# A change to a kernel

A Trainium2 kernel in raw Bass. Each change is traced through the code before it is run; then its result is given, and at the end why.

## The inputs

From the reference program:

~~~python
D_MODEL = 1024
BATCH = 1
SEQ = 256
DEPTH = 4
GRID_W = 64
CTX_LEN = 256
N_MIXERS = 3
N_HEADS = 16
HEAD_DIM = D_MODEL // N_HEADS
WIN_H = 8
WIN_W = 16
CONV_W = 3
POOL_WINDOWS = (2, 4, 8, 16)
N_POOL_GROUPS = len(POOL_WINDOWS)
POOL_GC = D_MODEL // N_POOL_GROUPS
D_FF = ((8 * D_MODEL // 3 + 255) // 256) * 256
N_MOD = 6
EPS = 1e-6
N_LAYERS_A = (DEPTH + 2) // 3
N_LAYERS_B = (DEPTH + 1) // 3
N_LAYERS_C = DEPTH // 3
kernel_name = "hybrid_natten_shortconv_pool_dit"
_drawn_inputs = setup_inputs
def setup_inputs(seed: int = 0) -> dict:
    key = jax.random.key(seed)
    ks = jax.random.split(key, 20)
    D, F = D_MODEL, D_FF
    f32 = jnp.float32
    def nrm(k, shape, s):
        return jax.random.normal(k, shape, f32) * s
    return {
        "x": nrm(ks[0], (BATCH, SEQ, D), 1.0),
        "c": nrm(ks[1], (BATCH, D), 1.0),
        "ctx": nrm(ks[2], (BATCH, CTX_LEN, D), 1.0),
        "c_ctx": nrm(ks[3], (D,), 1.0),
        "adaln_w": nrm(ks[4], (DEPTH, D, N_MOD * D), 0.5 * D ** -0.5),
        "adaln_b": nrm(ks[5], (DEPTH, N_MOD * D), 0.02),
        "norm_mix_g": 1.0 + nrm(ks[6], (DEPTH, D), 0.05),
        "norm_ffn_g": 1.0 + nrm(ks[7], (DEPTH, D), 0.05),
        "ffn_w1": nrm(ks[8], (DEPTH, D, F), D ** -0.5),
        "ffn_w3": nrm(ks[9], (DEPTH, D, F), D ** -0.5),
        "ffn_w2": nrm(ks[10], (DEPTH, F, D), F ** -0.5),
        "na_w_qkv": nrm(ks[11], (N_LAYERS_A, D, 3 * D), D ** -0.5),
        "na_w_o": nrm(ks[12], (N_LAYERS_A, D, D), D ** -0.5),
        "na_rpb": nrm(ks[13], (N_LAYERS_A, N_HEADS, 2 * WIN_H - 1, 2 * WIN_W - 1), 0.2),
        "sc_w_in": nrm(ks[14], (N_LAYERS_B, D, 3 * D), D ** -0.5),
        "sc_conv_w": nrm(ks[15], (N_LAYERS_B, CONV_W, D), CONV_W ** -0.5),
        "sc_w_out": nrm(ks[16], (N_LAYERS_B, D, D), D ** -0.5),
        "pool_w": nrm(ks[17], (N_LAYERS_C, N_POOL_GROUPS, POOL_GC, POOL_GC), POOL_GC ** -0.5),
        "pool_scale": 1.0 + nrm(ks[18], (N_LAYERS_C, D), 0.1),
        "final_g": 1.0 + nrm(ks[19], (D,), 0.05),
    }
def setup_inputs(seed=0):
    import zlib
    import numpy as np
    out = dict(_drawn_inputs(seed))
    spreads = {}
    factors = {'na_rpb': 8.0}
    for name, (base, spread) in spreads.items():
        noise = np.random.default_rng([zlib.crc32(name.encode()), seed]).standard_normal(out[name].shape)
        drawn = base * np.exp(spread * noise) if base else spread * noise
        out[name] = __import__('jax').numpy.asarray(drawn.astype(out[name].dtype))
    for name, factor in factors.items():
        out[name] = (out[name] * factor).astype(out[name].dtype)
    return out
~~~

## The kernel

This version passes the check below. Parts that the changes do not touch are left out, as marked.

~~~python
from contextlib import ExitStack
from typing import NamedTuple
import numpy as np
import concourse.bass as bass
from concourse import mybir
F32 = mybir.dt.float32
F32R = mybir.dt.float32r
ALU = mybir.AluOpType
ACT = mybir.ActivationFunctionType
AXX = mybir.AxisListType.X
P = 128
EPS = 1e-6
GRID_W = 64
WIN_W = 16
CONV_W = 3
POOL_WINDOWS = (2, 4, 8, 16)
N_MOD = 6
BIG = 3.0e38
UC = 256
AC = 512
PAD = 8
# ... lines 22 to 36 left out
    total = ph.units // 2
    cuts = sorted({0, min(ph.ada_iters, total), total - 1, total})
# ... lines 39 to 47 left out
    phases = []
    counts = {"unit": 0, "ada": 0, "chunk": 0}
    groups = N_MOD * kt * P // AC
    def add(name, layer, units, slabs, tokens, ada_iters=0, ada_layer=0, ada_group=0, chunks=0, **kw):
# ... lines 52 to 59 left out
    for layer in range(depth):
        kind = layer % 3
        last = layer == depth - 1
# ... lines 63 to 75 left out
        nxt = 0 if last else 1
# ... lines 77 to 79 left out
        add("up", layer, tiles[0], kt, tok, per[0], layer + 1, 0, tiles[0] // 2, fresh=True)
        add("down", layer, 2 * wide, tiles[0] // 2, tok, per[1], layer + 1, per[0])
        add("up", layer, tiles[1], kt, tok, per[2], layer + 1, per[0] + per[1], tiles[1] // 2,
            tile0=tiles[0])
        add("down", layer, 2 * wide, tiles[1] // 2, tok, tile0=tiles[0])
    return phases
def build(nc, x, c, ctx, c_ctx, adaln_w, adaln_b, norm_mix_g, norm_ffn_g, ffn_w1, ffn_w3, ffn_w2,
          na_w_qkv, na_w_o, na_rpb, sc_w_in, sc_conv_w, sc_w_out, pool_w, pool_scale, final_g, out):
    _, SEQ, D = x.shape
    CTX = ctx.shape[1]
    DEPTH = adaln_w.shape[0]
    FF = ffn_w1.shape[2]
    HEADS, DR, DC = na_rpb.shape[1:]
    KT = D // P
    TOK = SEQ + CTX
    ROWS = SEQ // GRID_W
    HD = D // HEADS
    SCALE = float(HD) ** -0.5
    FT = FF // P
    NC = N_MOD * KT
    AG = AC // P
    assert (SEQ, CTX, HD, DEPTH, DR // 2 + 1) == (256, 256, 64, 4, 8) and ROWS <= 8 and FF % UC == 0
    phases = plan(KT, FT, DEPTH, TOK, SEQ)
# ... lines 103 to 107 left out
    def new(name, shape, dt=F32):
        t = at(name, shape, dt, place[0])
        place[0] += (int(np.prod(shape)) * 4 + 63) // 64 * 64
        return t
    xT = new("xT", [KT, TOK])
    hhi = new("hhi", [KT, TOK], F32R)
    hlo_at = place[0]
    hlo = new("hlo", [KT, TOK], F32R)
    raw = new("raw", [2, 8, UC])
    whi = new("whi", [2, 8, UC], F32R)
    wlo = new("wlo", [2, 8, UC], F32R)
# ... lines 119 to 130 left out
    PW = SEQ + 2 * PAD
    hp = at("hp", [KT * 2, PW], F32, u_at)
    pw = at("pw", [3, 2, 4, PW], F32, u_at + KT * 2 * PW * 4)
    fin = at("fin", [KT, SEQ], F32, u_at)
    fout = at("fout", [SEQ // P, D], F32, u_at + KT * SEQ * 4)
    PG = 2 * D // AC
    apro = [at(f"apro{g}", [KT, AC], F32, u_at + g * KT * AC * 4) for g in range(PG - 1)]
# ... lines 138 to 150 stand in the diff
    stage = at("stage", [3, P], F32, work_at)
    arow = at("arow", [2, AC], F32, work_at + 2 * TOK * 4)
    braw = new("braw", [2, 2, ROWS * GRID_W])
    biasm = new("biasm", [2, 2, ROWS * GRID_W])
    ones = new("ones", [P])
# ... lines 156 to 158 left out
    ratio = new("ratio", [len(POOL_WINDOWS), 2 * PAD])
    vecs = new("vecs", [3 * P])
    sc = new("sc", [KT, 2])
    modv = new("modv", [2, 2, NC])
# ... lines 163 to 168 stand in the diff
    rinv = new("rinv", [8])
    assert place[0] <= nc.sbuf_usable_end, place[0]
    pair = [nc.alloc_psum_tensor(f"pair{p}", [P, 2, 512], F32) for p in range(2)]
    sbank = [pair[0][:, 0, :], pair[0][:, 1, :], pair[1][:, 0, :], pair[1][:, 1, :]]
    ptb = [nc.alloc_psum_tensor(f"ptb{p}", [P, 512], F32) for p in range(2)]
    adap = nc.alloc_psum_tensor("adap", [P, 512], F32)
    ssp = nc.alloc_psum_tensor("ssp", [P, 512], F32)
    obank = [adap, ssp]
    psP = [pair[p][:, :, :] for p in range(2)]
    V_B = 0
    V_GM = DEPTH * NC
    V_GF = V_GM + DEPTH * KT
    V_CW = V_GF + DEPTH * KT
    V_PS = V_CW + CONV_W * KT
    V_FG = V_PS + KT
# ... lines 184 to 202 left out
    def sem(name):
        return nc.alloc_semaphore(name)
    raw_in = [sem("raw_in0"), sem("raw_in1")]
    ada_in = [sem("ada_in0"), sem("ada_in1")]
    hi_done, lo_done, pe_done = sem("hi_done"), sem("lo_done"), sem("pe_done")
    drained = [sem("drained0"), sem("drained1")]
    ada_ops, ada_reduced = sem("ada_ops"), sem("ada_reduced")
    gs_ready, tb_ready, uhi_done, u_done = sem("gs_ready"), sem("tb_ready"), sem("uhi_done"), sem("u_done")
# ... lines 211 to 216 stand in the diff
    tr_done, pt_done, pv_done, ri_done, o_done = (sem("tr_done"), sem("pt_done"), sem("pv_done"),
                                                  sem("ri_done"), sem("o_done"))
    ot_done, ot_hi, ot_free = sem("ot_done"), sem("ot_hi"), sem("ot_free")
    bias_in = [sem("bias_in0"), sem("bias_in1")]
    bias_ready = sem("bias_ready")
    small_in, x_in = sem("small_in"), [sem("x_in0"), sem("x_in1")]
    apro_in = [sem(f"apro_in{g}") for g in range(PG)]
    arow_done, arow_out = sem("arow_done"), sem("arow_out")
    pool_c, consts = sem("pool_chain"), sem("consts")
    vt_done, vecs_done, silu_done, apro_done = sem("vt_done"), sem("vecs_done"), sem("silu_done"), sem("apro_done")
    xtr_done, x_init = sem("xtr_done"), sem("x_init")
    pads_ready, sums_ready = sem("pads_ready"), sem("sums_ready")
    fin_tr, fin_ev, stored = sem("fin_tr"), sem("fin_ev"), sem("stored")
    def norm_tokens(r):
        return SEQ if r >= 2 * DEPTH - 1 else TOK
# ... lines 232 to 237 left out
    def width(qt):
        return TOK if qt < SEQ // P else CTX
    def finals(ph):
        return ph.name in ("wo", "scout", "pool") or (ph.name == "down" and ph.tile0 > 0)
    def norm_of(ph):
# ... lines 243 to 250 stand in the diff
        return slice(s * SEQ, (s + 1) * SEQ)
    def ada_src(layer, group, half):
        v = adaln_w[layer].rearrange("(k p) n -> p k n", p=P)
        return v[:, 4 * half:4 * half + 4, bass.ds(group * AC, AC)]
    def weight_src(ph, i, par):
# ... lines 256 to 258 left out
        if ph.name in "qkv":
# ... lines 260 to 273 left out
        k0 = ph.tile0 + par * ph.slabs
        return ffn_w2[ph.layer].rearrange(rows, p=P)[:, k0:k0 + ph.slabs, bass.ds(i * UC, UC)]
    def window_sums(g, eng, link):
        src, lo, hi, step, k = hp[:, 4 * g:4 * g + 4, :], 0, PW, 1, 0
        ins = None
        while 2 * step <= POOL_WINDOWS[g]:
            if ins:
                link(ins)
            dst = pw[:, 2 if g == len(POOL_WINDOWS) - 1 else g % 2, k % 2, :, :]
# ... lines 283 to 288 left out
    with nc.Block() as block:
        @block.sync
        def _(sp):
# ... lines 292 to 326 left out
            for k, ph in enumerate(phases):
                nxt = following.get(k)
# ... lines 329 to 345 left out
        def _(pool):
            links = [0]
            def link(ins):
                links[0] += 1
                ins.then_inc(pool_c, 1)
                pool.wait_ge(pool_c, links[0])
            link(nc.gpsimd.memset(ident[:, :], 0.0))
            nc.gpsimd.affine_select(out=ident[:, :], in_=ident[:, :], compare_op=ALU.not_equal, fill=1.0,
                                    base=0, pattern=[[-1, P]], channel_multiplier=1).then_inc(consts, 1)
            nc.gpsimd.memset(ones[:, :], 1.0).then_inc(consts, 1)
            nc.gpsimd.memset(epst[:, :], EPS).then_inc(consts, 1)
            pool.wait_ge(consts, 3)
            link(nc.gpsimd.memset(flip[:, :], 0.0))
            for p0 in range(0, P, GRID_W):
                m = flip[p0:p0 + GRID_W, :]
                ins = nc.gpsimd.affine_select(out=m, in_=m, compare_op=ALU.not_equal, fill=1.0,
                                              base=-(p0 + GRID_W - 1), pattern=[[1, P]], channel_multiplier=1)
# ... lines 363 to 366 left out
            for p0 in range(0, P, GRID_W):
                m = mask[p0:p0 + GRID_W, 0:GRID_W - WIN_W]
                link(nc.gpsimd.affine_select(out=m, in_=m, compare_op=ALU.is_ge, fill=-BIG,
                                             base=hw - (GRID_W - 1), pattern=[[1, GRID_W - WIN_W]],
                                             channel_multiplier=1))
                m = mask[p0:p0 + GRID_W, WIN_W:GRID_W]
                link(nc.gpsimd.affine_select(out=m, in_=m, compare_op=ALU.is_ge, fill=-BIG,
                                             base=GRID_W - 1 + hw - 1 - WIN_W,
                                             pattern=[[-1, GRID_W - WIN_W]], channel_multiplier=-1))
            for g, win in enumerate(POOL_WINDOWS):
                hw = win // 2
                for e in range(hw):
                    nc.gpsimd.memset(ratio[:, g, e:e + 1], win / (e + hw))
                for e in range(1, hw):
                    nc.gpsimd.memset(ratio[:, g, 2 * PAD - e:2 * PAD - e + 1], win / (e + hw))
# ... lines 382 to 388 stand in the diff
                J, B = JOBS[layer], JBASE[layer]
                def masks(j, start):
                    for par in range(2):
# ... lines 392 to 396 left out
                        nc.gpsimd.tensor_tensor(
                            biasm[:, par, :, :].rearrange("p q (r c) -> p (q r) c", c=GRID_W),
                            braw[:, par, :, :].rearrange("p q (r c) -> p (q r) c", c=GRID_W),
                            wide_mask, ALU.add).then_inc(bias_ready, 1)
# ... lines 401 to 406 left out
        def _(pe):
            mm, tp = nc.tensor.matmul, nc.tensor.transpose
            def reduce_ada(ph, i):
                a = i * 2 + (ph.ada_unit0 + 1)
                pe.wait_ge(ada_ops, a * 8 + 8)
                for s in range(2):
                    for t in range(AG):
                        col = (i + ph.ada_group) * AG + (s * NC + t)
# ... lines 415 to 422 stand in the diff
                if ph.name == "scout":
# ... lines 424 to 444 stand in the diff
                        t = slice(tt * P, (tt + 1) * P)
                        o = out[:, tt // 2, tt % 2 * UC:(tt % 2 + 1) * UC]
                        for kt in range(ph.slabs):
                            mm(o, hhi[:, kt, t], whi[:, par, kt, :], start=kt == 0, stop=False)
                            mm(o, hlo[:, kt, t], whi[:, par, kt, :], start=False, stop=False)
                            ins = mm(o, hhi[:, kt, t], wlo[:, par, kt, :], start=False,
                                     stop=kt == ph.slabs - 1)
                        if reduced and tt == 0:
                            reduce_ada(*reduced)
                    ins.then_inc(pe_done, 1)
                    return
# ... lines 456 to 483 stand in the diff
                NJ = J * KT
                last_v = [p for p in phases if p.name == "v" and p.layer == layer][0]
                uses = (last_v.unit0 + last_v.units) // 2
                keep_warm(6)
                pe.wait_ge(drained[0], uses)
                pe.wait_ge(drained[1], uses)
# ... lines 490 to 506 left out
                def values(t):
# ... lines 508 to 515 left out
                    c0 = (2 * j + p) * HD
# ... lines 517 to 575 left out
            for kt in range(KT // 2, KT):
                turn_x(kt)
            first_ada(1)
# ... lines 579 to 585 stand in the diff
            owed = None
            for ph in phases:
# ... lines 588 to 602 stand in the diff
                    reduce_ada(*owed)
                    owed = None
# ... lines 605 to 617 stand in the diff
        @block.scalar
        def _(act):
            go = nc.scalar.activation
            def split_hi(ph, i, par):
                n = i * 2 + (ph.unit0 + par)
                act.wait_ge(raw_in[par], (i + (ph.unit0 // 2 + 1)) * 16)
                if not (isinstance(i, int) and n < 2):
                    act.wait_ge(pe_done, n - 1)
                go(whi[:, par, 0:ph.slabs, :], raw[:, par, 0:ph.slabs, :], ACT.Copy).then_inc(hi_done, 1)
            def square(r, i, m, n):
# ... lines 628 to 635 stand in the diff
                nn = i * 2 + (ph.unit0 + par)
                src = pair[par][:, :, 0:n]
                if ph.name in ("q", "k"):
                    act.wait_ge(pe_done, nn + 1)
                    if ph.name == "k":
                        go(kT[:, bass.ds(u * 2, 2), 0:n], src, ACT.Copy).then_inc(drained[par], 1)
                        return
                    for m in range(2):
                        first = pair[par][:, m, GRID_W - 1:GRID_W]
                        turned = bass.AP(first.tensor, first.offset,
                                         [list(first.ap[0]), [GRID_W, n // GRID_W], [-1, GRID_W]])
                        ins = go(qT[:, u * 2 + m, 0:n].rearrange("p (r c) -> p r c", c=GRID_W), turned,
                                 ACT.Copy, scale=SCALE)
                    ins.then_inc(drained[par], 1)
                elif ph.name == "v":
                    act.wait_ge(pe_done, nn + 1)
                    go(vt[:, :, bass.ds(u * UC, UC)],
                       pair[par][:, :, :].rearrange("p a (b c) -> p (a b) c", c=UC), ACT.Copy)\
                        .then_inc(drained[par], 1)
                elif ph.name == "up" and par == 0:
                    act.wait_ge(pe_done, nn + 1)
                    act.wait_ge(drained[1], i + ph.unit0 // 2)
                    go(gs[:, :, 0:n], src, ACT.Silu).then_inc(drained[par], 1)
                elif ph.name == "conv" and par == 0:
                    act.wait_ge(pe_done, nn + 1)
                    act.wait_ge(drained[1], i + ph.unit0 // 2)
                    go(gs[:, :, 0:n], src, ACT.Copy).then_inc(drained[par], 1)
            def chunk_hi(dst, n, ready, count):
                act.wait_ge(ready, count)
# ... lines 665 to 691 stand in the diff
                def exps(j, idx, start):
                    _, qt = job(layer, idx)
                    w = width(qt)
# ... lines 695 to 700 left out
                    go(prob[:, idx % 4, 0:w], sbank[idx % 4][:, TOK - w:TOK], ACT.Exp,
                       bias=nmx[:, idx:idx + 1], accum_out=rsum[:, idx:idx + 1]).then_inc(p_done, 1)
# ... lines 703 to 733 left out
            go(vecs[:, 0:V_END], ptb[0][:, 0:V_END], ACT.Copy).then_inc(vecs_done, 1)
# ... lines 735 to 737 left out
            def copy_rows(g):
                act.wait_ge(apro_done, g + 1)
                if g >= 2:
                    act.wait_ge(arow_out, g - 1)
# ... lines 742 to 766 stand in the diff
                            if ph.name == "up" and par == 1:
                                chunk_hi(uhi[:, bass.ds(i * 2, 2), 0:ph.tokens], ph.tokens,
                                         drained[1], i + (ph.unit0 // 2 + 1))
                            if ph.name == "gateb":
# ... lines 771 to 777 stand in the diff
                                else:
                                    continue
                                r = norm_of(ph)
                                act.wait_ge(xt_done, q + pair_base(r) + 1)
                                square(r, q, 0, ph.tokens)
                                act.wait_ge(drained[par], i + (ph.unit0 // 2 + 1))
                                square(r, q, 1, ph.tokens)
                    iterate(act, first, count, body)
                if ph.name == "v":
# ... lines 787 to 794 stand in the diff
            for t in range(SEQ // P):
                act.wait_ge(fin_tr, t + 1)
                for b in range(2):
                    go(fout[:, t, b * 512:(b + 1) * 512], sbank[2 * t + b], ACT.Copy).then_inc(fin_ev, 1)
        @block.vector
        def _(dve):
            links = [0]
            def link(ins):
                links[0] += 1
                ins.then_inc(chain_s, 1)
                dve.wait_ge(chain_s, links[0])
            tt, ts, stt = nc.vector.tensor_tensor, nc.vector.tensor_scalar, nc.vector.scalar_tensor_tensor
            def split_lo(ph, i, par):
                n = i * 2 + (ph.unit0 + par)
                dve.wait_ge(hi_done, n + 1)
                tt(wlo[:, par, 0:ph.slabs, :], raw[:, par, 0:ph.slabs, :],
                   whi[:, par, 0:ph.slabs, :].bitcast(F32), ALU.subtract).then_inc(lo_done, 1)
            def ada(ph, i, par):
                a = i * 2 + (ph.ada_unit0 + par)
                dve.wait_ge(ada_in[par], (i + (ph.ada_unit0 // 2 + 1)) * 16)
                if par == 0 and not (isinstance(i, int) and a < 2):
                    dve.wait_ge(ada_reduced, i + ph.ada_unit0 // 2)
# ... lines 817 to 828 left out
            def take_mod(layer, part0, part1, extra=None):
                c0, c1 = part0 * KT, part1 * KT
                for s in range(2):
                    ins = tt(modv[:, layer % 2, s, c0:c1], adap[:, s * NC + c0:s * NC + c1],
                             vecs[:, V_B + layer * NC + c0:V_B + layer * NC + c1], ALU.add)
                link(ins)
            def chunk_lo(chunk, hi, lo, n):
                dve.wait_ge(uhi_done, chunk + 1)
                tt(lo, tb[:, :, 0:n], hi.bitcast(F32), ALU.subtract).then_inc(u_done, 1)
            def residual(ph, i, par, q, last_sum):
                part = 5 if ph.name == "down" else 2
                for m in range(2):
                    for s in range(ph.tokens // SEQ):
                        xa = xT[:, q * 2 + m, cols(s)]
                        if ph.name == "pool":
                            gate = pgate[:, s, bass.ds(q * 2 + m, 1)]
                        else:
                            gate = modv[:, ph.layer % 2, s, bass.ds(q * 2 + (part * KT + m), 1)]
                        ins = stt(out=xa, in0=pair[par][:, m, cols(s)], scalar=gate, in1=xa,
                                  op0=ALU.mult, op1=ALU.add)
# ... lines 849 to 854 stand in the diff
                    dve.wait_ge(acc_done, q * 2 + (7 * r + m + 1))
# ... lines 856 to 862 stand in the diff
                    return
# ... lines 864 to 909 stand in the diff
                if g == len(POOL_WINDOWS) - 1:
                    dve.wait_ge(sums_ready, 1)
                else:
                    link(window_sums(g, nc.vector, link))
# ... lines 914 to 925 left out
            def attention(layer):
# ... lines 927 to 957 left out
                def out_lo(j):
                    n = J // 4 * P
                    for half in range(2):
                        dve.wait_ge(ot_hi, j * 2 + (2 * KT * a + half + 1))
                        c0 = half * n
# ... lines 963 to 980 left out
            def drain(ph, i, par):
# ... lines 982 to 995 left out
                elif ph.name == "conv" and par == 1:
# ... lines 997 to 1001 left out
                    dve.wait_ge(drained[1], i + (ph.unit0 // 2 + 1))
                    o = 0
                    for tap, (d0, s0) in ((1, (0, 0)), (0, (1, 0)), (2, (0, 1))):
                        w = SEQ - (tap != 1)
                        for m in range(2):
                            dst = cv[:, i * 2 + m, :].rearrange("p (s t) -> p s t", s=2)[:, :, d0:d0 + w]
# ... lines 1008 to 1016 left out
                elif ph.name in ("wo", "scout", "pool"):
                    dve.wait_ge(pe_done, nn + 1)
                    residual(ph, i, par, i * 2 + par, True)
                elif ph.name == "down":
                    dve.wait_ge(pe_done, nn + 1)
                    dve.wait_ge(drained[1 - par], i + (ph.unit0 // 2 + par))
                    residual(ph, i, par, i, par == 1 and finals(ph))
            start_squares(0)
            for kt in range(KT):
                dve.wait_ge(xtr_done, kt + 1)
                nc.vector.tensor_copy(xT[:, kt, :], sbank[kt % 4]).then_inc(x_init, 1)
# ... lines 1028 to 1044 stand in the diff
                for first, count, with_ada, last in sections(ph):
                    def body(i):
# ... lines 1047 to 1059 stand in the diff
                            if ph.name == "up" and par == 1:
                                t = bass.ds(i * 2, 2)
                                chunk_lo(i + ph.chunk0, uhi[:, t, 0:ph.tokens], ulo[:, t, 0:ph.tokens], ph.tokens)
                            if ph.name == "gateb":
                                chunk_lo(q + ph.chunk0, yhi[:, t, :], ylo[:, t, :], ph.tokens)
                            if finals(ph):
# ... lines 1066 to 1068 left out
                                elif par == 1 and not last:
                                    add_squares(norm_of(ph), i, ph.tokens)
                    iterate(dve, first, count, body)
                if ph.name == "v":
                    if ph.ada_iters:
                        dve.wait_ge(ada_reduced, ph.ada_unit0 // 2 + ph.ada_iters)
                        take_mod(0, 2, 5)
                    attention(ph.layer)
                if ph.name == "wo" and ph.ada_iters:
                    dve.wait_ge(ada_reduced, ph.ada_unit0 // 2 + ph.ada_iters)
                    take_mod(0, 5, 6)
                if finals(ph):
                    r = norm_of(ph)
                    pooled = pools(r)
                    if pooled:
                        nl = r // 2
                        for s in range(2):
                            ins = tt(pgate[:, s, :], modv[:, nl % 2, s, 2 * KT:3 * KT],
                                     vecs[:, V_PS:V_PS + KT], ALU.mult)
# ... lines 1088 to 1095 stand in the diff
_INS = ["x", "c", "ctx", "c_ctx", "adaln_w", "adaln_b", "norm_mix_g", "norm_ffn_g", "ffn_w1", "ffn_w3",
        "ffn_w2", "na_w_qkv", "na_w_o", "na_rpb", "sc_w_in", "sc_conv_w", "sc_w_out", "pool_w",
        "pool_scale", "final_g"]
# ... lines 1099 to 1114 left out
~~~

## The check

Each version is built for the chip and then run in the instruction-level simulator with its race detector on. The run must end, and the outputs must be finite and agree with the reference within bounds. A version can fail by a data race, a semaphore race, a deadlock, NaN or inf, wrong values, a read of memory that it has not written, or a refusal by the build. The simulator fills memory that was never written with NaN and refuses most reads of bytes that still belong to an earlier tile. The race detector takes semaphore waits and drains, with what follows from them, as order. Queue order serves between TensorE's matmuls and transposes, except in the row-tile case below; on another engine it does not order a compute instruction's write after an earlier compute instruction's read, whatever the distance. It also counts as data races, when nothing orders them, two engines on one PSUM bank and 32-partition quadrant, reads included; two matmuls from different row tiles of one tiling mode into one bank and quadrant; and two Pool instructions in which different Q7 cores both read or both write the same 16 partitions, the cores being counted from each operand's start partition. A wait on an engine's compute instruction covers its earlier compute instructions. Most reads of SBUF or PSUM bytes last written under another tensor's name are refused, padding included.

## Change 1, to the kernel above

~~~diff
--- before.py
+++ after.py
@@ -138,13 +138,13 @@
     apro += [at(f"apro{PG - 1}", [KT, AC], F32, araw_at)]
     xtok = at("xtok", [TOK // P, D], F32, hlo_at)
     work_at = place[0]
-    TR = 3
+    TR = 6
     gs = new("gs", [2, TOK])
     tb = new("tb", [2, TOK])
     sq = new("sq", [2, TOK])
     acc2 = new("acc2", [2, TOK])
     rstd = new("rstd", [TOK])
-    tr = new("tr", [TR, TOK])
+    tr = new("tr", [TR, SEQ])
     prob = at("prob", [4, TOK], F32, work_at)
     ptsb = at("ptsb", [2, TOK], F32, work_at + 4 * TOK * 4)
     otok = at("otok", [TOK // P, P], F32, work_at + 6 * TOK * 4)
@@ -163,6 +163,7 @@
     moda = new("moda", [2, KT])
     pgate = new("pgate", [2, KT])
     epst = new("epst", [1])
+    preload = new("preload", [len(phases)])
     nmx = new("nmx", [8])
     mx = new("mx", [2, 8])
     rsum = new("rsum", [8])
@@ -211,6 +212,7 @@
     conv_ops = sem("conv_ops")
     xt_done, sq_done, acc_done, ss_done, sd_done = (sem("xt_done"), sem("sq_done"), sem("acc_done"),
                                                      sem("ss_done"), sem("sd_done"))
+    half_done = sem("half_done")
     t_done, hh_done, h_done = sem("t_done"), sem("hh_done"), sem("h_done")
     chain_s = sem("dve_chain")
     s_done, mx_done, nm_done, p_done = sem("s_done"), sem("mx_done"), sem("nm_done"), sem("p_done")
@@ -243,8 +245,12 @@
         return 2 * ph.layer + (2 if ph.name == "down" else 1)
     def pair_base(r):
         return (KT // 2) * (r - 1)
+    def streams(r):
+        return norm_tokens(r) // SEQ
+    def stream_base(r):
+        return sum(streams(q) for q in range(r))
     def h_base(r):
-        return KT * sum(1 for q in range(r) if not pools(q))
+        return KT * sum(streams(q) for q in range(r) if not pools(q))
     def pools(r):
         return r % 2 == 0 and (r // 2) % 3 == 2 and r < 2 * DEPTH
     def cols(s):
@@ -382,7 +388,7 @@
             wide_mask = mask[:, :].unsqueeze(1).to_broadcast([P, 2 * ROWS, GRID_W])
             def widest_sums():
                 r = [q for q in range(2 * DEPTH) if pools(q)][0]
-                pool.wait_ge(hh_done, KT * (r + 1))
+                pool.wait_ge(hh_done, KT * stream_base(r + 1))
                 pool.wait_ge(pads_ready, 1)
                 window_sums(len(POOL_WINDOWS) - 1, nc.gpsimd, link).then_inc(sums_ready, 1)
             for a, layer in enumerate(ATT):
@@ -415,8 +421,7 @@
                         ins = mm(adap[:, bass.ds(col, 1)], acc[:, s, t * P:(t + 1) * P], ones[:, 0:1],
                                  start=True, stop=True)
                 ins.then_inc(ada_reduced, 1)
-            def source(ph, kt, par):
-                n = slice(0, ph.tokens)
+            def source(ph, kt, par, n):
                 if ph.name == "down":
                     t = par * ph.slabs + kt
                     return uhi[:, t, n], ulo[:, t, n]
@@ -424,21 +429,53 @@
                     return yhi[:, kt, n], ylo[:, kt, n]
                 return hhi[:, kt, n], hlo[:, kt, n]
             def slab_wait(ph, i, par, kt):
-                if ph.fresh and par == 0:
-                    r = 2 * ph.layer + (1 if ph.name == "up" else 0)
-                    pe.wait_ge(h_done, h_base(r) + kt + 1)
+                if ph.name == "k" and par == 0 and kt == 0:
+                    pe.wait_ge(h_done, h_base(2 * ph.layer + 1))
                 elif ph.name == "scout" and par == 0 and kt % 2 == 0:
                     pe.wait_ge(u_done, ph.chunk0 - KT // 2 + kt // 2 + 1)
                 elif ph.name == "down" and (par * ph.slabs + kt) % 2 == 0 or ph.name == "down" and kt == 0:
                     chunks = (HALF if ph.tile0 == 0 else FT - HALF) // 2
                     pe.wait_ge(u_done, ph.chunk0 - chunks + (par * ph.slabs + kt) // 2 + 1)
-            def unit(ph, i, par, start, reduced=None):
+            def ready(ph, i, par):
                 n = i * 2 + (ph.unit0 + par)
                 if ph.name == "pool":
                     pe.wait_ge(u_done, ph.chunk0 + 2 * i + par + 1)
                 pe.wait_ge(lo_done, n + 1)
                 if not (isinstance(i, int) and n < 2):
                     pe.wait_ge(drained[par], i + ph.unit0 // 2)
+            def slab(ph, i, par, kt, n):
+                k0 = 2 * (2 * i + par) if ph.name == "pool" else 0
+                a, b = source(ph, k0 + kt, par, n)
+                for m in range(2):
+                    w = slice(m * P, (m + 1) * P)
+                    o = pair[par][:, m, n]
+                    mm(o, whi[:, par, kt, w], a, start=kt == 0, stop=False)
+                    mm(o, whi[:, par, kt, w], b, start=False, stop=False)
+                    ins = mm(o, wlo[:, par, kt, w], a, start=False, stop=kt == ph.slabs - 1)
+                return ins
+            def first_units(ph):
+                r = 2 * ph.layer + (1 if ph.name == "up" else 0)
+                for s in range(ph.tokens // SEQ):
+                    for par in range(2):
+                        if s == 0:
+                            ready(ph, 0, par)
+                        for kt in range(ph.slabs):
+                            if par == 0:
+                                pe.wait_ge(h_done, h_base(r) + s * KT + kt + 1)
+                            ins = slab(ph, 0, par, kt, cols(s))
+                        if s == ph.tokens // SEQ - 1:
+                            ins.then_inc(pe_done, 1)
+            def last_unit(ph, i):
+                ready(ph, i, 1)
+                for s in range(2):
+                    for kt in range(ph.slabs):
+                        ins = slab(ph, i, 1, kt, cols(s))
+                        if s == 1 and kt == min(ph.slabs - 2, 4):
+                            sum_squares(norm_of(ph), 0)
+                    ins.then_inc(pe_done if s else half_done, 1)
+                sum_squares(norm_of(ph), 1)
+            def unit(ph, i, par, start, reduced=None):
+                ready(ph, i, par)
                 out = pair[par]
                 if ph.name == "v":
                     for tt in range(ph.tokens // P):
@@ -456,28 +493,20 @@
                 for kt in range(ph.slabs):
                     if start:
                         slab_wait(ph, i, par, kt)
-                    k0 = 2 * (2 * i + par) if ph.name == "pool" else 0
-                    a, b = source(ph, k0 + kt, par)
-                    for m in range(2):
-                        w = slice(m * P, (m + 1) * P)
-                        o = out[:, m, 0:ph.tokens]
-                        mm(o, whi[:, par, kt, w], a, start=kt == 0, stop=False)
-                        mm(o, whi[:, par, kt, w], b, start=False, stop=False)
-                        ins = mm(o, wlo[:, par, kt, w], a, start=False, stop=kt == ph.slabs - 1)
+                    ins = slab(ph, i, par, kt, slice(0, ph.tokens))
                     if reduced and kt == 1:
                         reduce_ada(*reduced)
                 ins.then_inc(pe_done, 1)
             def keep_warm(count):
                 for _ in range(count):
                     mm(ptb[1][:, 0:P], ident[:, :], ident[:, :], start=True, stop=True)
-            def sum_squares(r):
-                n = norm_tokens(r)
+            def sum_squares(r, s):
                 pe.wait_ge(acc_done, 7 * (r + 1))
-                mm(ssp[:, 0:n], ones[:, :], acc2[:, 0, 0:n], start=True, stop=False)
-                mm(ssp[:, 0:n], ones[:, :], acc2[:, 1, 0:n], start=False, stop=False)
+                mm(ssp[:, cols(s)], ones[:, :], acc2[:, 0, cols(s)], start=True, stop=False)
+                mm(ssp[:, cols(s)], ones[:, :], acc2[:, 1, cols(s)], start=False, stop=False)
+                pe.wait_ge(sq_done, KT * r + (KT - 1 + s if streams(r) == 2 else KT))
                 for m in range(2):
-                    pe.wait_ge(sq_done, KT * r + KT - 1 + m)
-                    ins = mm(ssp[:, 0:n], ones[:, :], sq[:, m, 0:n], start=False, stop=m == 1)
+                    ins = mm(ssp[:, cols(s)], ones[:, :], sq[:, m, cols(s)], start=False, stop=m == 1)
                 ins.then_inc(ss_done, 1)
             def attention(layer):
                 J, B = JOBS[layer], JBASE[layer]
@@ -579,7 +608,8 @@
             turn_ada(0)
             first_ada(2)
             turn_ada(1)
-            sum_squares(0)
+            sum_squares(0, 0)
+            sum_squares(0, 1)
             first_ada(3)
             turn_ada(2)
             turn_ada(3)
@@ -588,15 +618,21 @@
                 if ph.name == "wo":
                     pe.wait_ge(ot_free, 2 * KT * (ATT.index(ph.layer) + 1))
                 total = ph.units // 2
-                cuts = sorted({0, 1, total, min(ph.ada_iters + 1, total)})
+                cuts = sorted({0, 1, total - 1, total, min(ph.ada_iters + 1, total)})
                 for first, end in zip(cuts, cuts[1:]):
                     def body(i):
                         if first == 0:
                             reduced = owed
                         else:
                             reduced = (ph, i - 1) if first <= ph.ada_iters else None
+                        if ph.fresh and first == 0:
+                            first_units(ph)
+                            return
                         unit(ph, i, 0, first == 0, reduced)
-                        unit(ph, i, 1, first == 0)
+                        if finals(ph) and streams(norm_of(ph)) == 2 and end == total and end - first == 1:
+                            last_unit(ph, i)
+                        else:
+                            unit(ph, i, 1, first == 0)
                     iterate(pe, first, end - first, body)
                 owed = (ph, total - 1) if ph.ada_iters == total else None
                 if owed and ph.name in ("v", "wo"):
@@ -605,13 +641,14 @@
                 if ph.name == "v":
                     attention(ph.layer)
                 if finals(ph):
-                    sum_squares(norm_of(ph))
+                    if streams(norm_of(ph)) == 1:
+                        sum_squares(norm_of(ph), 0)
                     if norm_of(ph) < 2 * DEPTH:
-                        keep_warm(26)
+                        keep_warm(12)
             for t in range(SEQ // P):
                 for kt in range(KT):
                     if t == 0:
-                        pe.wait_ge(t_done, KT * 2 * DEPTH + kt + 1)
+                        pe.wait_ge(t_done, KT * stream_base(2 * DEPTH) + kt + 1)
                     ins = tp(sbank[2 * t + kt // 4][:, kt % 4 * P:(kt % 4 + 1) * P],
                              fin[:, kt, t * P:(t + 1) * P], ident[:, :])
                 ins.then_inc(fin_tr, 1)
@@ -628,8 +665,14 @@
                 if not (isinstance(i, int) and i == 0):
                     act.wait_ge(acc_done, i * 2 + (7 * r + m))
                 elif r:
-                    act.wait_ge(ss_done, r)
+                    act.wait_ge(ss_done, stream_base(r))
                 go(sq[:, m, 0:n], xT[:, i * 2 + m, 0:n], ACT.Square).then_inc(sq_done, 1)
+            def last_squares(r, s):
+                act.wait_ge(acc_done, 7 * (r + 1))
+                for m in range(2):
+                    ins = go(sq[:, m, cols(s)], xT[:, KT - 2 + m, cols(s)], ACT.Square)
+                    if m or streams(r) == 1:
+                        ins.then_inc(sq_done, 1)
             def drain(ph, i, par):
                 n = ph.tokens
                 u = i * 2 + par
@@ -665,27 +708,26 @@
                 go(dst, tb[:, :, 0:n], ACT.Copy).then_inc(uhi_done, 1)
             def pool_hi(g):
                 chunk_hi(hhi[:, 2 * g:2 * g + 2, :], TOK, tb_ready, g + 1)
-            def root(r):
-                n = norm_tokens(r)
-                act.wait_ge(ss_done, r + 1)
+            def root(r, s):
+                act.wait_ge(ss_done, stream_base(r) + s + 1)
                 if r:
-                    act.wait_ge(t_done, KT * r)
-                go(rstd[:, 0:n], ssp[:, 0:n], ACT.Sqrt, bias=epst[:, 0:1], scale=1.0 / D).then_inc(sd_done, 1)
-            def norm(r):
-                n = norm_tokens(r)
+                    act.wait_ge(t_done, KT * stream_base(r))
+                go(rstd[:, cols(s)], ssp[:, cols(s)], ACT.Sqrt, bias=epst[:, 0:1], scale=1.0 / D)\
+                    .then_inc(sd_done, 1)
+            def norm(r, nxt):
                 layer, mix = r // 2, r % 2 == 0
                 if r == 2 * DEPTH:
                     return
-                for kt in range(KT):
-                    act.wait_ge(t_done, KT * r + kt + 1)
-                    for s in range(n // SEQ):
-                        bias = modv[:, layer % 2, s, (0 if mix else 3) * KT + kt:(0 if mix else 3) * KT + kt + 1]
-                        if mix and layer % 3 == 2:
-                            dst = hp[:, 2 * kt + s, PAD:PAD + SEQ]
-                        else:
-                            dst = hhi[:, kt, cols(s)]
-                        ins = go(dst, tr[:, kt % TR, cols(s)], ACT.Identity, bias=bias)
-                    ins.then_inc(hh_done, 1)
+                for s in range(streams(r)):
+                    for kt in range(KT):
+                        p = s * KT + kt
+                        act.wait_ge(t_done, KT * stream_base(r) + p + 1)
+                        b0 = (0 if mix else 3) * KT + kt
+                        dst = hp[:, 2 * kt + s, PAD:PAD + SEQ] if pools(r) else hhi[:, kt, cols(s)]
+                        go(dst, tr[:, p % TR, :], ACT.Identity, bias=modv[:, layer % 2, s, b0:b0 + 1])\
+                            .then_inc(hh_done, 1)
+                    if s == 0 and nxt:
+                        split_hi(nxt, 0, 1)
             def attention(layer):
                 J, B = JOBS[layer], JBASE[layer]
                 a = ATT.index(layer)
@@ -742,25 +784,30 @@
                 go(arow[0:2, g % 2, :], ptb[g % 2][0:2, :], ACT.Copy).then_inc(arow_done, 1)
             for kt in range(KT):
                 act.wait_ge(x_init, kt + 1)
-                square(0, kt // 2, kt % 2, TOK)
+                if kt < KT - 2:
+                    square(0, kt // 2, kt % 2, TOK)
                 if kt == KT // 2:
                     copy_rows(0)
+            for s in range(2):
+                last_squares(0, s)
             copy_rows(1)
             split_hi(phases[0], 0, 0)
             copy_rows(2)
-            split_hi(phases[0], 0, 1)
-            root(0)
+            root(0, 0)
+            root(0, 1)
             copy_rows(3)
-            norm(0)
+            norm(0, phases[0])
             for k, ph in enumerate(phases):
                 nxt = following.get(k)
+                if finals(ph) or ph.name == "v":
+                    go(preload[:, k:k + 1], epst[:, 0:1], ACT.Exp if ph.name == "v" else ACT.Sqrt)
                 for first, count, ada, last in sections(ph):
                     def body(i):
                         for par in range(2):
                             drain(ph, i, par)
                             if not last:
                                 split_hi(ph, i + 1, par)
-                            elif nxt:
+                            elif nxt and not (finals(ph) and par == 1):
                                 split_hi(nxt, 0, par)
                             if ph.name == "pool" and not last:
                                 pool_hi(i * 2 + par + 2)
@@ -771,7 +818,9 @@
                                 chunk_hi(yhi[:, bass.ds((i * 2 + par) * 2, 2), 0:ph.tokens], ph.tokens,
                                          drained[par], i + (ph.unit0 // 2 + 1))
                             if finals(ph):
-                                if ph.name != "down":
+                                if last and par == 1:
+                                    continue
+                                elif ph.name != "down":
                                     q = i * 2 + par
                                 elif par == 1:
                                     q = i
@@ -787,8 +836,14 @@
                     attention(ph.layer)
                 if finals(ph):
                     r = norm_of(ph)
-                    root(r)
-                    norm(r)
+                    for s in range(streams(r)):
+                        if s == 0 and streams(r) == 2:
+                            act.wait_ge(xt_done, pair_base(r + 1))
+                        else:
+                            act.wait_ge(drained[1], (ph.unit0 + ph.units) // 2)
+                        last_squares(r, s)
+                        root(r, s)
+                    norm(r, nxt)
                     if pools(r):
                         for g in range(2):
                             pool_hi(g)
@@ -849,6 +904,22 @@
                     if last_sum and m == 0:
                         ins.then_inc(xt_done, 1)
                 ins.then_inc(drained[par], 1)
+            def last_residual(ph):
+                part = 5 if ph.name == "down" else 2
+                if ph.name == "down":
+                    dve.wait_ge(drained[0], (ph.unit0 + ph.units) // 2)
+                for s in range(2):
+                    if s == 0:
+                        dve.wait_ge(half_done, norm_of(ph))
+                    else:
+                        dve.wait_ge(pe_done, ph.unit0 + ph.units)
+                    for m in range(2):
+                        t = KT - 2 + m
+                        c0 = part * KT + t
+                        gate = pgate[:, s, t:t + 1] if ph.name == "pool" else modv[:, ph.layer % 2, s, c0:c0 + 1]
+                        ins = stt(out=xT[:, t, cols(s)], in0=pair[1][:, m, cols(s)], scalar=gate,
+                                  in1=xT[:, t, cols(s)], op0=ALU.mult, op1=ALU.add)
+                    ins.then_inc(drained[1] if s else xt_done, 1)
             def add_squares(r, q, n):
                 for m in range(2):
                     dve.wait_ge(sq_done, q * 2 + (KT * r + m + 1))
@@ -856,7 +927,7 @@
                     tt(acc2[:, m, 0:n], acc2[:, m, 0:n], sq[:, m, 0:n], ALU.add).then_inc(acc_done, 1)
             def start_squares(r):
                 if r:
-                    dve.wait_ge(ss_done, r)
+                    dve.wait_ge(ss_done, stream_base(r))
                 nc.vector.memset(acc2[:, :, :], 0.0).then_inc(acc_done, 1)
             def scales(r):
                 if r == 2 * DEPTH:
@@ -864,46 +935,47 @@
                 layer, mix = r // 2, r % 2 == 0
                 v0 = (V_GM if mix else V_GF) + layer * KT
                 p0 = (1 if mix else 4) * KT
-                for s in range(norm_tokens(r) // SEQ):
+                for s in range(streams(r)):
                     ins = stt(out=moda[:, s, :], in0=modv[:, layer % 2, s, p0:p0 + KT], scalar=1.0,
                               in1=vecs[:, v0:v0 + KT], op0=ALU.add, op1=ALU.mult)
                 link(ins)
-            def reciprocal(r):
-                n = norm_tokens(r)
-                dve.wait_ge(sd_done, r + 1)
-                link(nc.vector.reciprocal(rstd[:, 0:n], rstd[:, 0:n]))
-            def norm(r):
-                n = norm_tokens(r)
+            def reciprocal(r, s):
+                dve.wait_ge(sd_done, stream_base(r) + s + 1)
+                link(nc.vector.reciprocal(rstd[:, cols(s)], rstd[:, cols(s)]))
+            def norm(r, nxt):
                 layer, mix = r // 2, r % 2 == 0
-                streams = n // SEQ
-                def tr_free(kt):
-                    if kt >= TR and pools(r):
-                        dve.wait_ge(hh_done, KT * r + kt - TR + 1)
-                    elif kt >= TR and r < 2 * DEPTH:
-                        dve.wait_ge(h_done, h_base(r) + kt - TR + 1)
-                def scaled(kt):
-                    tr_free(kt)
-                    for s in range(streams):
-                        a = vecs[:, V_FG + kt:V_FG + kt + 1] if r == 2 * DEPTH else moda[:, s, kt:kt + 1]
-                        dst = fin[:, kt, :] if r == 2 * DEPTH else tr[:, kt % TR, cols(s)]
-                        ins = stt(out=dst, in0=xT[:, kt, cols(s)], scalar=a, in1=rstd[:, cols(s)],
-                                  op0=ALU.mult, op1=ALU.mult)
-                    ins.then_inc(t_done, 1)
-                def low(kt):
-                    dve.wait_ge(hh_done, KT * r + kt + 1)
-                    if mix and layer % 3 == 2:
-                        return
-                    for s in range(streams):
-                        c0 = (0 if mix else 3) * KT + kt
-                        ins = stt(out=hlo[:, kt, cols(s)], in0=tr[:, kt % TR, cols(s)],
-                                  scalar=modv[:, layer % 2, s, c0:c0 + 1],
-                                  in1=hhi[:, kt, cols(s)].bitcast(F32), op0=ALU.add, op1=ALU.subtract)
-                    ins.then_inc(h_done, 1)
-                for kt in range(KT + 1):
-                    if kt < KT:
-                        scaled(kt)
-                    if kt and r < 2 * DEPTH:
-                        low(kt - 1)
+                base = KT * stream_base(r)
+                pieces = KT * streams(r)
+                def scaled(p):
+                    s, kt = p // KT, p % KT
+                    if p >= TR and r < 2 * DEPTH:
+                        if pools(r):
+                            dve.wait_ge(hh_done, base + p - TR + 1)
+                        else:
+                            dve.wait_ge(h_done, h_base(r) + p - TR + 1)
+                    final = r == 2 * DEPTH
+                    stt(out=fin[:, kt, :] if final else tr[:, p % TR, :], in0=xT[:, kt, cols(s)],
+                        scalar=vecs[:, V_FG + kt:V_FG + kt + 1] if final else moda[:, s, kt:kt + 1],
+                        in1=rstd[:, cols(s)], op0=ALU.mult, op1=ALU.mult).then_inc(t_done, 1)
+                def low(p):
+                    s, kt = p // KT, p % KT
+                    dve.wait_ge(hh_done, base + p + 1)
+                    c0 = (0 if mix else 3) * KT + kt
+                    stt(out=hlo[:, kt, cols(s)], in0=tr[:, p % TR, :],
+                        scalar=modv[:, layer % 2, s, c0:c0 + 1],
+                        in1=hhi[:, kt, cols(s)].bitcast(F32), op0=ALU.add, op1=ALU.subtract)\
+                        .then_inc(h_done, 1)
+                for p in range(pieces + 1):
+                    if p == KT and nxt:
+                        split_lo(nxt, 0, 1)
+                    if p == KT and streams(r) == 2:
+                        reciprocal(r, 1)
+                    if p < pieces:
+                        scaled(p)
+                    if p and r < 2 * DEPTH and not pools(r):
+                        low(p - 1)
+                if pools(r):
+                    dve.wait_ge(hh_done, base + pieces)
             def pooled_tiles(ph, g):
                 win = POOL_WINDOWS[g]
                 hw = win // 2
@@ -1028,17 +1100,17 @@
                 if kt % 2 and kt < KT - 1:
                     add_squares(0, kt // 2, TOK)
             split_lo(phases[0], 0, 0)
-            split_lo(phases[0], 0, 1)
-            reciprocal(0)
+            reciprocal(0, 0)
             dve.wait_ge(vecs_done, 1)
             dve.wait_ge(arow_out, PG)
             take_mod(0, 0, 2)
             scales(0)
-            norm(0)
+            norm(0, phases[0])
             for k, ph in enumerate(phases):
                 nxt = following.get(k)
                 if finals(ph):
                     start_squares(norm_of(ph))
+                split_last = finals(ph) and streams(norm_of(ph)) == 2
                 if ph.name == "down" and ph.tile0 and ph.layer < DEPTH - 1:
                     dve.wait_ge(ada_reduced, ph.ada_unit0 // 2)
                     take_mod(ph.layer + 1, 0, N_MOD)
@@ -1047,13 +1119,16 @@
                         for par in range(2):
                             if with_ada:
                                 ada(ph, i, par)
-                            drain(ph, i, par)
+                            if last and par == 1 and split_last:
+                                last_residual(ph)
+                            else:
+                                drain(ph, i, par)
                             if ph.name == "gateb":
                                 q = i * 2 + par
                                 t = bass.ds(q * 2, 2)
                             if not last:
                                 split_lo(ph, i + 1, par)
-                            elif nxt:
+                            elif nxt and not (finals(ph) and par == 1):
                                 split_lo(nxt, 0, par)
                             if ph.name == "pool" and not last:
                                 pooled_tiles(ph, i * 2 + par + 2)
@@ -1088,8 +1163,8 @@
                         nc.vector.memset(hp[:, :, 0:PAD], 0.0)
                         nc.vector.memset(hp[:, :, PAD + SEQ:PW], 0.0).then_inc(pads_ready, 1)
                     scales(r)
-                    reciprocal(r)
-                    norm(r)
+                    reciprocal(r, 0)
+                    norm(r, nxt)
                     if pooled:
                         pooled_tiles(following[k], 0)
                         pooled_tiles(following[k], 1)
~~~

### Trace

1. The diff, in order.
 - `TR` goes 3→6 and `tr` becomes `[TR, SEQ]`. New `preload` SBUF row, new semaphore `half_done`.
 - `streams`, `stream_base` and `h_base` count 256-token pieces. The Pool wait on `hh_done` is rescaled.
 - PE: `source` takes `n`. `ready`, `slab`, `first_units` and `last_unit` are new, and `unit` uses them (banks of `pair`). `sum_squares(r, s)` does half of `ssp`. `cuts` gains `total - 1`, `keep_warm` shrinks, and the final `t_done` wait is rescaled.
 - ACT: `square` waits on `stream_base(r)`. `last_squares`, `root(r, s)` and `norm(r, nxt)` go by stream. A preloading activation is added, and `split_hi(nxt, 0, 1)` moves into `norm`.
 - DVE: `last_residual`, `reciprocal(r, s)`, `norm` by piece. `split_lo(nxt, 0, 1)` moves into `norm`.

2. Space. `tr` was 3·512·4 = 6144 bytes and is 6·256·4 = 6144 bytes. `preload` holds one float per phase, which the 64-byte rounding keeps to a cache line or a few. `preload` is only written, so no unwritten read arises there. Growth is negligible.

3. Do the piece counts agree? `norm_tokens` gives 512 up to r=6 and 256 for r=7 and 8, so `streams` is 2 for r=0..6 and 1 after. DVE `scaled(p)` adds one to `t_done` per piece: 16 for r=0. ACT for r=1 waits `KT * stream_base(1) + p + 1` = 16+1 for p=0, which matches. For r=8 the PE waits 8·15+kt+1, and r=0..7 give 7·16+8 = 120. This agrees.

4. Slot reuse in `tr`: piece p=6 takes slot 0. DVE waits `h_done` ≥ `h_base(r)+1`, which is set by its own `low(0)`, issued at p=1. `low(0)` waits `hh_done`, the ACT read. Both readers of slot 0 are therefore done. For the pooled norm the wait is `hh_done` at base+1, and `low` is skipped. The slots close.

5. `sq_done`: `square` runs six times per r. `last_squares` adds one at m=1 for each of the two streams, giving 8r+7 then 8r+8. `sum_squares` waits `KT - 1 + s`, so 8r+7 and 8r+8. With one stream both m increment, reaching 8r+8. No count is missed.

6. Can `last_unit` and `last_residual` hang? For r=1 the PE finishes s=0 and raises `half_done` to 1. DVE waits `half_done` ≥ `norm_of(ph)` = 1. It runs two residuals and raises `xt_done` to 4, since three pairs came before. ACT waits `xt_done` ≥ `pair_base(2)` = 4. `last_squares(1, 0)` then raises `sq_done` to 15, which releases `sum_squares(1, 0)` inside the PE's s=1 loop. Six two-stream finals, r=1..6, each raise `half_done` once, so the value r is right. No cycle appears on this path.

7. What do the PE and DVE touch between `half_done` and the end of the unit? `pair[1]` is `[P, 2, 512]` of fp32, so `pair[1][:, m, :]` is 2048 bytes: one whole PSUM bank per m. `cols(0)` and `cols(1)` are the lower and upper halves of that same bank, not two banks.
 - PE, s=0: `slab(ph, i, 1, kt, cols(0))` writes columns 0–255 of banks m=0 and m=1. After kt=7, `ins.then_inc(pe_done if s else half_done, 1)` releases DVE.
 - PE, s=1: there is no wait before kt=0. `mm(o, whi..., a, start=kt == 0...)` writes `pair[1][:, m, 256:512]`, the same banks, on all four quadrants.
 - DVE: `dve.wait_ge(half_done, norm_of(ph))`, then `stt(... in0=pair[1][:, m, cols(s)] ...)` reads columns 0–255 of bank m.

8. Does any wait separate those two? The PE's next wait is in `sum_squares(norm_of(ph), 0)`, called after slab kt = `min(8 - 2, 4)` = 4 for `wo`. Its `sq_done` wait follows the DVE reads through `xt_done` and ACT, so slabs 5..7 are ordered after them. Slabs 0..4 at s=1, 5·2·3 = 30 matmuls, stand before that wait. They come after `half_done` and have no order with the two DVE reads. Disjoint columns do not help: the Trainium skill's PSUM page says two engines on one bank × quadrant collide whatever the address, TensorE write against VectorE read included. It asks for guarding by bank. The check counts this pair as a data race.

9. Could left-out lines order it? `last_unit`, `slab`, `ready` and `last_residual` are printed in full. `ready(ph, i, 1)` runs before s=0, so no wait lies hidden between. The path is taken when `finals(ph) and streams(norm_of(ph)) == 2 and end == total and end - first == 1`. For `wo` of layer 0, r=1, the added `total - 1` cut makes the last section one trip. DVE enters on `last and par == 1 and split_last`, and `sections` also cuts at `total - 1`. Both sides run.

10. A second place of the same kind: `ssp` is one bank. `sum_squares(r, 0)` raises `ss_done`, and ACT `root(r, 0)` reads `ssp[:, cols(0)]`. In `sum_squares(r, 1)` the two matmuls on `acc2`, the first with `start=True`, precede the `sq_done` wait. The earlier `acc_done` wait is already met, and nothing on the PE waits for `sd_done`. They write the upper half of the bank with no order against the Sqrt read. For r=0 the prologue calls `sum_squares(0, 0)` and `sum_squares(0, 1)` back to back, while ACT runs `root(0, 0)` on the first count. That case partly rests on where `apro_done` is raised, which is left out. For r=1 the printed lines suffice.

11. The values themselves: `start=True` for s=1 clears the bank's written-bits after the s=0 group has ended, and data is kept. Group s=0 needs no later accumulation, so no wrong sum follows. In `first_units`, both streams of both units end before `pe_done`, and the drains wait for that. No engine reads `pair` in between.

12. Weighing. Counts, slots and sums close. The unordered bank accesses of steps 7–8 occur on every schedule: the PE goes straight on into the bank that DVE has just been released to read. Step 10 adds a like conflict on `ssp`. The forecast is a data race by PSUM bank conflict, with no hang found ahead of it.

Verdict before the run: it fails with a data race (chance of passing: 4 in 100).

### Result

The version failed with a data race.

~~~text
PsumBankConflict: PSUM bank conflict (core 0): Activation READ(ssp) and the earlier PE WRITE(ssp) both use PSUM bank 7, partitions 0-31, and nothing orders them: the earlier instruction is PE instruction #75 and engine Activation is only synchronized with PE instructions through #71.
Prior Instruction I-1435 :  PE Matmult out=[dt.float32@ssp_set+256:[[512, 128], [1, 256]]] in=[dt.float32@sq_76_set+768:[[1024, 128], [1, 256]], dt.float32@ones_87_set:[[128, 128], [1, 128]]] start_tensor_calc=False stop_tensor_calc=True tile_size=(128, 128) tile_position=(0, 0)  update:S[ss_done]++1
Current Instruction I-11696 : ACT Activation wait:S[ss_done]>=1 out=[dt.float32@rstd_78_set:[[512, 128], [1, 256]]] in=[dt.float32@ssp_set:[[512, 128], [1, 256]], dt.float32@epst_97_set:[[1, 128], [1, 1]], 0.0009765625, 0] func=ActivationFunctionType.Sqrt  update:S[sd_done]++1
~~~

## Trying a fix

Step 10: PE #75 ends `sum_squares(0, 1)`; `root(0, 0)`, waiting `ss_done` >= 1, is ordered only through #71, and both use bank 7. PE must wait for `sd_done` before the second half. Steps 7–8's conflict needs streams in separate `pair[1]` banks, m groups run consecutively.

~~~diff
--- before.py
+++ after.py
@@ -444,10 +444,10 @@
                 if not (isinstance(i, int) and n < 2):
                     pe.wait_ge(drained[par], i + ph.unit0 // 2)
-            def slab(ph, i, par, kt, n):
+            def slab(ph, i, par, kt, n, ms=(0, 1), dst=None):
                 k0 = 2 * (2 * i + par) if ph.name == "pool" else 0
                 a, b = source(ph, k0 + kt, par, n)
-                for m in range(2):
+                for m in ms:
                     w = slice(m * P, (m + 1) * P)
-                    o = pair[par][:, m, n]
+                    o = pair[par][:, m, n] if dst is None else dst
                     mm(o, whi[:, par, kt, w], a, start=kt == 0, stop=False)
                     mm(o, whi[:, par, kt, w], b, start=False, stop=False)
@@ -469,8 +469,9 @@
                 ready(ph, i, 1)
                 for s in range(2):
-                    for kt in range(ph.slabs):
-                        ins = slab(ph, i, 1, kt, cols(s))
-                        if s == 1 and kt == min(ph.slabs - 2, 4):
-                            sum_squares(norm_of(ph), 0)
+                    for m in range(2):
+                        for kt in range(ph.slabs):
+                            ins = slab(ph, i, 1, kt, cols(s), (m,), pair[1][:, s, cols(m)])
+                            if s == 1 and m == 1 and kt == min(ph.slabs - 2, 4):
+                                sum_squares(norm_of(ph), 0)
                     ins.then_inc(pe_done if s else half_done, 1)
                 sum_squares(norm_of(ph), 1)
@@ -503,4 +504,6 @@
             def sum_squares(r, s):
                 pe.wait_ge(acc_done, 7 * (r + 1))
+                if s:
+                    pe.wait_ge(sd_done, stream_base(r) + s)
                 mm(ssp[:, cols(s)], ones[:, :], acc2[:, 0, cols(s)], start=True, stop=False)
                 mm(ssp[:, cols(s)], ones[:, :], acc2[:, 1, cols(s)], start=False, stop=False)
@@ -918,5 +921,5 @@
                         c0 = part * KT + t
                         gate = pgate[:, s, t:t + 1] if ph.name == "pool" else modv[:, ph.layer % 2, s, c0:c0 + 1]
-                        ins = stt(out=xT[:, t, cols(s)], in0=pair[1][:, m, cols(s)], scalar=gate,
+                        ins = stt(out=xT[:, t, cols(s)], in0=pair[1][:, s, cols(m)], scalar=gate,
                                   in1=xT[:, t, cols(s)], op0=ALU.mult, op1=ALU.add)
                     ins.then_inc(drained[1] if s else xt_done, 1)
~~~

The `sd_done` wait puts each first-half Sqrt before the second half's writes. `last_residual` reads bank 0 of `pair[1]` while PE fills bank 1, and each m group ends before the next `start=True` clears the written bits. The new wait could deadlock, but `root(r, 0)` needs only the first sum, and the message shows ACT reaching it with PE through #71. A fault in left-out lines remains possible; passing is likelier. Chance of passing: 77 in 100.

The patched version passed the check.

The run confirms that the patched version, not run on a chip, builds and shows no race or deadlock. The patch cures the fault. It gives up the overlap of the second sum with the first Sqrt. No run tested the `pair[1]` hunks alone; "needs" is too strong there, since a wait would also order it. "`root(r, 0)` needs only the first sum" is false: for r ≥ 1 it also waits `t_done`.

## Why change 1 failed

The rule comes from the message and the Trainium skill's PSUM page: two engines on one bank and quadrant collide, disjoint columns included. In the passing kernel one call wrote all columns and `ss_done` rose after its last matmul, so the Sqrt met no later write. On a chip the run would go wrong when the two overlap: `PSUM_COLLISION`, status 1004 and mostly wrong reads (not run).

The trace in hindsight. The forecast was right. Step 10 found the reported bank and pair of calls (the reported write is the last `sq` matmul, not one on `acc2`), but the trace ranked `pair[1]` (steps 7–8) first, and the message names `ssp`, in the prologue. The result settles step 10's doubt about r=0, which leaned on left-out lines: no `apro_done` wait orders the pair.

Step 11 is false: "both streams of both units end before `pe_done`". Unit 0 raises `pe_done` after its own s=1 slabs, before unit 1's s=1 slabs, which use other banks, so it is harmless.

Two details are also false, without effect on the forecast. Step 9 credits the added `total - 1` cut with the one-trip last section of `wo`: its `q = i * 2 + par` covers KT/2 = 4 pairs, so `total` is 2 and the cut at 1 stood already. A layer's second `down`, with no `ada_iters`, needs the new one. Step 1 says `unit` uses all four new functions, but it calls only `ready` and `slab`; `body` calls the other two.

The `pair[1]` fault stands in the printed lines but was not reported. The patched version lacks it: `pair[1][:, s, cols(m)]` gives each stream its own bank.

To carry over. When a change splits one PSUM result into column halves with separate completion counts, check whether both halves share a bank and quadrant: the reader released by the first half then meets the writer of the second, unless a wait orders the two.
